# A change to a kernel

A Trainium2 kernel in Tile. Each change is traced through the code before it is run; then its result is given, and at the end why.

## The inputs

From the reference program:

~~~python
D_MODEL = 2048
BATCH = 1
SEQ = 256
DEPTH = 2
N_A = DEPTH // 2
N_B = DEPTH - N_A
POOL_WINDOWS = (2, 4, 8, 16)
N_POOL_GROUPS = len(POOL_WINDOWS)
POOL_GROUP = D_MODEL // N_POOL_GROUPS
N_DIFF_HEADS = D_MODEL // 256
DIFF_HEAD_DIM = D_MODEL // N_DIFF_HEADS // 2
V_HEAD_DIM = 2 * DIFF_HEAD_DIM
ROT_DIM = DIFF_HEAD_DIM // 4
ROPE_THETA = 500000.0
Q_BLOCK = 128
D_FF = -(-8 * D_MODEL // (3 * 256)) * 256
EPS = 1e-6
kernel_name = "yoco_pool_diffattn_hybrid"
_drawn_inputs = setup_inputs
def setup_inputs(seed: int = 0) -> dict:
    key = jax.random.key(seed)
    ks = jax.random.split(key, 20)
    f32 = jnp.float32
    D = D_MODEL
    def gain(k, shape):
        return 1.0 + 0.05 * jax.random.normal(k, shape, f32)
    return {
        "x": jax.random.normal(ks[0], (BATCH, SEQ, D), f32),
        "norm_mix_pre": gain(ks[1], (DEPTH, D)),
        "norm_mix_post": gain(ks[2], (DEPTH, D)),
        "norm_ffn_pre": gain(ks[3], (DEPTH, D)),
        "norm_ffn_post": gain(ks[4], (DEPTH, D)),
        "w_pool": jax.random.normal(ks[5], (N_A, N_POOL_GROUPS, POOL_GROUP, POOL_GROUP), f32) * POOL_GROUP ** -0.5,
        "pool_scale": 1.0 + 0.1 * jax.random.normal(ks[6], (N_A, D), f32),
        "kv_norm": gain(ks[7], (D,)),
        "w_kv": jax.random.normal(ks[8], (D, 2 * D), f32) * D ** -0.5,
        "w_q": jax.random.normal(ks[9], (N_B, D, D), f32) * D ** -0.5,
        "lambda_q1": 0.1 * jax.random.normal(ks[10], (N_B, DIFF_HEAD_DIM), f32),
        "lambda_k1": 0.1 * jax.random.normal(ks[11], (N_B, DIFF_HEAD_DIM), f32),
        "lambda_q2": 0.1 * jax.random.normal(ks[12], (N_B, DIFF_HEAD_DIM), f32),
        "lambda_k2": 0.1 * jax.random.normal(ks[13], (N_B, DIFF_HEAD_DIM), f32),
        "subln_gain": gain(ks[14], (N_B, V_HEAD_DIM)),
        "w_o": jax.random.normal(ks[15], (N_B, D, D), f32) * D ** -0.5,
        "w_ffn_gate": jax.random.normal(ks[16], (DEPTH, D, D_FF), f32) * D ** -0.5,
        "w_ffn_up": jax.random.normal(ks[17], (DEPTH, D, D_FF), f32) * D ** -0.5,
        "w_ffn_down": jax.random.normal(ks[18], (DEPTH, D_FF, D), f32) * D_FF ** -0.5,
    }
def setup_inputs(seed=0):
    import zlib
    import numpy as np
    out = dict(_drawn_inputs(seed))
    spreads = {}
    factors = {}
    for name, (base, spread) in spreads.items():
        noise = np.random.default_rng([zlib.crc32(name.encode()), seed]).standard_normal(out[name].shape)
        drawn = base * np.exp(spread * noise) if base else spread * noise
        out[name] = __import__('jax').numpy.asarray(drawn.astype(out[name].dtype))
    for name, factor in factors.items():
        out[name] = (out[name] * factor).astype(out[name].dtype)
    return out
~~~

## The kernel

This version passes the check below.

~~~python
import math
from contextlib import ExitStack
import numpy as np
import concourse.bass as bass
import concourse.tile as tile
from concourse import mybir
from concourse.masks import make_identity
from concourse._compat import with_exitstack
F32 = mybir.dt.float32
F32R = mybir.dt.float32r
I32 = mybir.dt.int32
AF = mybir.ActivationFunctionType
ALU = mybir.AluOpType
AX = mybir.AxisListType
PSUM = bass.MemoryType.PSUM
P = 128
D = 2048
S = 256
NT = D // P
DFF = 5632
FT = DFF // P
NH = 8
HD = 128
VD = 256
ROT = 32
CB = 512
KC = 2
AHEAD = 3
WINDOWS = (2, 4, 8, 16)
EPS = 1e-6
SPAN = 144
LAMBDA_INIT = 0.8 - 0.6 * math.exp(-0.3 * 1)
SCALE = HD ** -0.5
MASKED = -1e30
LAM = 5 * NT + 2
NCOL = LAM + 4
RSQRT_SEED = float(0x5F3759DF)
@with_exitstack
def yoco_kernel(ctx: ExitStack, tc: tile.TileContext, ins, out):
    nc = tc.nc
    const = ctx.enter_context(tc.tile_pool(name="const", bufs=1))
    hlp = ctx.enter_context(tc.tile_pool(name="hlp", bufs=70))
    wp = ctx.enter_context(tc.tile_pool(name="wp", bufs=3))
    tmp = ctx.enter_context(tc.tile_pool(name="tmp", bufs=2))
    tiny = ctx.enter_context(tc.tile_pool(name="tiny", bufs=2))
    psm = ctx.enter_context(tc.tile_pool(name="psm", bufs=6, space=PSUM))
    pss = ctx.enter_context(tc.tile_pool(name="pss", bufs=2, space=PSUM))
    count = [0]
    def uid(s):
        count[0] += 1
        return f"{s}_{count[0]}"
    def slot(dtype=F32):
        return hlp.tile([P, 512], dtype, tag="hl", name=uid("hl"))
    def bank():
        return psm.tile([P, 512], F32, tag="mm", name=uid("mm"))
    def side():
        return pss.tile([P, 512], F32, tag="ms", name=uid("ms"))
    def half(tag="h", bufs=8):
        return tmp.tile([P, 256], F32, tag=tag, name=uid(tag), bufs=bufs)
    def small(n, tag, dtype=F32, bufs=2):
        return tiny.tile([P, n], dtype, tag=tag, name=uid(tag), bufs=bufs)
    xrow = [[slot() for _ in range(4)] for _ in range(2)]
    x_in = ins["x"][0]
    for c in range(4):
        for tb in range(2):
            nc.sync.dma_start(xrow[tb][c], x_in[tb * P:(tb + 1) * P, c * CB:(c + 1) * CB])
    band = []
    for i in range(2):
        band.append(slot()[:, :2 * (SPAN + 16)].rearrange("p (g u) -> p g u", g=2))
        nc.sync.dma_start(band[i], ins["band"][:, 2 * i:2 * i + 2, :])
    cols = const.tile([P, NCOL], F32, name="cols")
    nc.gpsimd.dma_start(cols, ins["cols"])
    ident = const.tile([P, P], F32, name="ident")
    make_identity(nc, ident)
    ones = const.tile([P, P], F32, name="ones")
    nc.gpsimd.memset(ones, 1.0)
    eps = const.tile([P, 1], F32, name="eps")
    nc.vector.memset(eps, EPS)
    mask = const.tile([P, 2 * P], F32, name="mask")
    nc.gpsimd.memset(mask, 0.0)
    nc.gpsimd.affine_select(
        out=mask[:, P:], in_=mask[:, P:], compare_op=ALU.is_ge, fill=MASKED,
        base=0, pattern=[[-1, P]], channel_multiplier=1,
    )
    specs = []
    def add_block(w, rows, c0):
        for r in range(0, rows, KC * P):
            specs.append(w[r:r + KC * P, c0:c0 + CB].rearrange("(kt p) n -> p kt n", p=P))
    for g in range(4):
        add_block(ins["w_pool"][0, g], CB, 0)
    def add_ffn(l):
        for b in range(DFF // CB):
            add_block(ins["w_ffn_gate"][l], D, b * CB)
            add_block(ins["w_ffn_up"][l], D, b * CB)
        for b in range(4):
            add_block(ins["w_ffn_down"][l], DFF, b * CB)
    add_ffn(0)
    for b in range(4):
        add_block(ins["w_kv"], D, b * CB)
    for b in range(4):
        add_block(ins["w_q"][0], D, b * CB)
    for b in range(4):
        add_block(ins["w_kv"], D, D + b * CB)
    for b in range(4):
        add_block(ins["w_o"][0], D, b * CB)
    add_ffn(1)
    ready = []
    loaded = []
    def load_weights(upto):
        while len(loaded) < min(upto, len(specs)):
            raw = wp.tile([P, KC, CB], F32, tag="wr", name=uid("wr"), bufs=4)
            nc.sync.dma_start(raw, specs[len(loaded)])
            loaded.append(raw)
    gate = [None, None]
    def behind(i, ins):
        if gate[i] is not None:
            tc.add_manual_dep(
                ins.ins, gate[i].ins.name,
                mybir.DependencyInfo(mybir.DependencyClass.NoSync, mybir.DependencyReason.DATA), reason="queue")
    def stage_weights(upto):
        while len(ready) < min(upto, len(specs)):
            i = len(ready)
            load_weights(i + 1)
            src = loaded[i]
            loaded[i] = None
            wh = wp.tile([P, KC, CB], F32R, tag="wh", name=uid("wh"), bufs=AHEAD + 1)
            wl = wp.tile([P, KC, CB], F32R, tag="wl", name=uid("wl"), bufs=AHEAD + 1)
            behind(0, nc.scalar.copy(wh, src))
            behind(1, nc.vector.tensor_tensor(out=wl, in0=src, in1=wh.bitcast(F32), op=ALU.subtract))
            ready.append((wh, wl))
            load_weights(i + 3)
    used = [0]
    def take_weights():
        i = used[0]
        used[0] += 1
        got = ready[i]
        ready[i] = None
        return got
    def next_weights():
        stage_weights(used[0] + 1 + AHEAD)
        return take_weights()
    later = []
    def run_later(n=1):
        for _ in range(min(n, len(later))):
            later.pop(0)()
    def block_t(xs, feed=None):
        ps = [bank() for _ in range(4)]
        last = len(xs) - 1
        for k0 in range(0, len(xs), KC):
            if feed is not None:
                feed(k0)
            wh, wl = next_weights()
            for n in range(4):
                cols = slice(n * P, (n + 1) * P)
                for j in range(KC):
                    k = k0 + j
                    nc.tensor.matmul(ps[n], wh[:, j, cols], xs[k], start=(k == 0), stop=False)
                    nc.tensor.matmul(ps[n][:, S:], wl[:, j, cols], xs[k][:, :S], start=False, stop=(k == last))
            run_later()
        return ps
    def block_r(xs, done, feed=None, tail=0):
        ps = [bank() for _ in range(2)]
        end = len(xs) - 1
        def product(tb, k0, w):
            hi = slice(tb * P, (tb + 1) * P)
            lo = slice(S + tb * P, S + (tb + 1) * P)
            for j in range(KC):
                k = k0 + j
                nc.tensor.matmul(ps[tb], xs[k][:, hi], w[0][:, j, :], start=(k == 0), stop=False)
                nc.tensor.matmul(ps[tb], xs[k][:, hi], w[1][:, j, :], start=False, stop=False)
                nc.tensor.matmul(ps[tb], xs[k][:, lo], w[0][:, j, :], start=False, stop=(k == end))
        tail *= KC
        for k0 in range(0, len(xs) - tail, KC):
            if feed is not None:
                feed(k0)
            w = next_weights()
            for tb in range(2):
                product(tb, k0, w)
            run_later()
        if tail:
            k1 = len(xs) - tail
            ws = []
            stage_weights(used[0] + AHEAD + 1)
            for k0 in range(k1, len(xs), KC):
                if feed is not None:
                    feed(k0)
                ws.append(take_weights())
                product(0, k0, ws[-1])
            done(0, ps[0])
            for i, w in enumerate(ws):
                product(1, k1 + i * KC, w)
            done(1, ps[1])
        else:
            for tb in range(2):
                done(tb, ps[tb])
    def collect(ps, dst):
        s = half()
        nc.scalar.copy(s, ps[:, S:])
        nc.vector.tensor_tensor(out=dst, in0=ps[:, :S], in1=s, op=ALU.add)
    def split(dst, src, gain):
        hi, lo = dst[:, :S], dst[:, S:]
        if gain is None:
            i0 = nc.scalar.copy(hi, src)
            i1 = nc.vector.tensor_tensor(out=lo, in0=src, in1=hi.bitcast(F32), op=ALU.subtract)
        else:
            i0 = nc.scalar.mul(hi, src, gain)
            i1 = nc.vector.scalar_tensor_tensor(
                out=lo, in0=src, scalar=gain, in1=hi.bitcast(F32), op0=ALU.mult, op1=ALU.subtract)
        return i0, i1
    def rsqrt(src, scale, base=None, first=False):
        n = src.shape[1]
        a = small(n, "rs_a")
        if base is None:
            nc.vector.tensor_scalar(out=a, in0=src, scalar1=scale, scalar2=EPS, op0=ALU.mult, op1=ALU.add)
        else:
            nc.vector.scalar_tensor_tensor(out=a, in0=src, scalar=scale, in1=base, op0=ALU.mult, op1=ALU.add)
        sd = small(n, "rs_sd")
        i0 = nc.scalar.activation(sd, src, AF.Sqrt, bias=eps if base is None else base, scale=scale)
        y = small(n, "rs_y")
        nc.vector.reciprocal(y, sd)
        y2 = small(n, "rs_y2")
        nc.vector.tensor_tensor(out=y2, in0=y, in1=y, op=ALU.mult)
        u = small(n, "rs_u")
        nc.vector.scalar_tensor_tensor(out=u, in0=y2, scalar=-0.5, in1=a, op0=ALU.mult, op1=ALU.mult)
        r = small(n, "rs_r", bufs=8)
        i1 = nc.vector.scalar_tensor_tensor(out=r, in0=u, scalar=1.5, in1=y, op0=ALU.add, op1=ALU.mult)
        if first:
            gate[:] = [i0, i1]
        return r
    def spread(r):
        dg = half()
        for tb in range(2):
            nc.vector.tensor_scalar(
                out=dg[:, tb * P:(tb + 1) * P], in0=ident, scalar1=r[tb], scalar2=None, op0=ALU.mult)
        ps = side()
        nc.tensor.matmul(ps[:, :S], ones, dg, start=True, stop=True)
        return ps[:, :S]
    def gain_at(c0):
        return lambda k: cols[:, c0 + k:c0 + k + 1]
    mix_pre = [gain_at(0), gain_at(NT)]
    ffn_pre = [gain_at(2 * NT), gain_at(3 * NT)]
    kv_gain = gain_at(4 * NT)
    lam_p = small(2, "lam_p")
    for i in range(2):
        nc.vector.tensor_tensor(
            out=lam_p[:, i:i + 1], in0=cols[:, LAM + 2 * i:LAM + 2 * i + 1],
            in1=cols[:, LAM + 2 * i + 1:LAM + 2 * i + 2], op=ALU.mult)
    ps = side()
    nc.tensor.matmul(ps[:, 0:2], ones, lam_p, start=True, stop=True)
    lam_e = small(2, "lam_e")
    nc.scalar.activation(lam_e, ps[:, 0:2], AF.Exp)
    neg_lam = const.tile([P, 1], F32, name="neg_lam")
    nc.vector.tensor_tensor(out=neg_lam, in0=lam_e[:, 1:2], in1=lam_e[:, 0:1], op=ALU.subtract)
    nc.vector.tensor_scalar(out=neg_lam, in0=neg_lam, scalar1=-LAMBDA_INIT, scalar2=None, op0=ALU.add)
    nc.scalar.activation(small(2, "warm"), lam_e, AF.Sqrt)
    subln = const.tile([P, 2], F32, name="subln")
    nc.vector.tensor_scalar(out=subln, in0=cols[:, 5 * NT:5 * NT + 2], scalar1=1.0 - LAMBDA_INIT, scalar2=None, op0=ALU.mult)
    def on_rows(v):
        rows = [slot() for _ in range(4)]
        def load(c):
            nc.sync.dma_start(rows[c], v[c * CB:(c + 1) * CB].partition_broadcast(P))
        return rows, [lambda c=c: load(c) for c in range(4)]
    def mean_rsqrt(ss, first=False):
        ms = small(1, "ms")
        nc.vector.tensor_reduce(out=ms, in_=ss, axis=AX.X, op=ALU.add)
        return rsqrt(ms, 1.0 / D, None, first)
    def square(src, total):
        nc.scalar.activation(slot(), src, AF.Square, accum_out=total)
    def sums():
        return [small(4, "ss", bufs=4) for _ in range(2)]
    ss = sums()
    for c in range(4):
        square(xrow[0][c], ss[0][:, c:c + 1])
        nc.vector.scalar_tensor_tensor(
            out=slot(), in0=xrow[1][c], scalar=1.0, in1=xrow[1][c], op0=ALU.mult, op1=ALU.mult,
            accum_out=ss[1][:, c:c + 1])
    r = [mean_rsqrt(ss[tb], True) for tb in range(2)]
    bs0, bs1 = [], []
    for i in range(2):
        b0 = slot()[:, :2 * SPAN].rearrange("p (g u) -> p g u", g=2)
        b1 = slot()[:, :2 * P].rearrange("p (g u) -> p g u", g=2)
        nc.vector.tensor_scalar(
            out=b0[:, :, :16], in0=band[i][:, :, SPAN:], scalar1=r[0], scalar2=None, op0=ALU.mult)
        nc.vector.tensor_scalar(
            out=b0[:, :, 16:], in0=band[i][:, :, 16:SPAN], scalar1=r[0], scalar2=None, op0=ALU.mult)
        i1 = nc.vector.tensor_scalar(
            out=b1, in0=band[i][:, :, :P], scalar1=r[1], scalar2=None, op0=ALU.mult)
        if i == 0:
            gate[1] = i1
        bs0 += [b0[:, 0, :], b0[:, 1, :]]
        bs1 += [b1[:, 0, :], b1[:, 1, :]]
    stage_weights(1)
    scale_rows, loads = on_rows(ins["pool_scale"][0])
    post_rows, more = on_rows(ins["norm_mix_post"][0])
    xs = [slot(F32R) for _ in range(NT)]
    def windows(k):
        g = k // 4
        ps = side()
        sl = slice((k % 4) * P, (k % 4 + 1) * P)
        nc.tensor.matmul(
            ps[:, :SPAN], xrow[0][g][:, sl], bs0[g], start=True, stop=False, skip_group_check=True)
        nc.tensor.matmul(
            ps[:, P:S], xrow[1][g][:, sl], bs1[g], start=False, stop=True, skip_group_check=True)
        ins = split(xs[k], ps[:, :S], mix_pre[0](k))
        if k == 1:
            gate[:] = ins
    def add(m, r, tb, c, sl=slice(0, CB)):
        return nc.vector.scalar_tensor_tensor(
            out=xrow[tb][c][:, sl], in0=m[tb][c][:, sl], scalar=r[tb],
            in1=xrow[tb][c][:, sl], op0=ALU.mult, op1=ALU.add)
    def residual(m, r, rest, gain, keep=None):
        xs = [slot(F32R) for _ in range(NT)]
        done = [0, 0]
        def turn(i):
            ps = side()
            for j in range(2):
                k = 2 * i + j
                for tb in range(2):
                    nc.tensor.transpose(
                        out=ps[:, j * S + tb * P:j * S + (tb + 1) * P],
                        in_=xrow[tb][k // 4][:, (k % 4) * P:(k % 4 + 1) * P], identity=ident)
            for j in range(2):
                ins = split(xs[2 * i + j], ps[:, j * S:(j + 1) * S], gain(2 * i + j))
            if i == 0:
                gate[:] = ins
            if keep is not None:
                nc.vector.tensor_copy(keep[i], ps)
        def feed(k0):
            while done[1] < min(NT // 2, k0 // 2 + 2):
                i = done[1]
                while done[0] < min(NT // 2, i + 3 if i else 1):
                    j = done[0]
                    for tb in range(2):
                        piece = slice(j % 2 * 256, (j % 2 + 1) * 256)
                        if tb == 1:
                            add(m, r, tb, j // 2, piece)
                        elif j >= 2:
                            behind(1, add(m, r, tb, j // 2, piece))
                    done[0] += 1
                turn(i)
                while rest:
                    behind(1, rest.pop(0)())
                done[1] += 1
        ss2 = sums()
        r_row = half("r_row", 1)
        r_col = []
        def squares(c):
            for tb in range(2):
                square(xrow[tb][c], ss2[tb][:, c:c + 1])
        later[:0] = [lambda: None] + [lambda c=c: squares(c) for c in range(4)] + [
            lambda: r_col.extend(mean_rsqrt(ss2[tb]) for tb in range(2)),
            lambda: nc.scalar.copy(r_row, spread(r_col)),
        ]
        return xs, feed, r_row, r_col
    def project(blocks, gain_rows, scale_rows=None, feed=None, tail=2, ready=None):
        m = [[slot() for _ in range(4)] for _ in range(2)]
        ss = sums()
        r = [None, None]
        base = [None, None]
        rest = []
        def finish(c, tb, ps):
            src = ps
            if scale_rows is not None:
                src = m[tb][c]
                nc.vector.tensor_tensor(out=src, in0=ps, in1=scale_rows[c], op=ALU.mult)
            square(src, ss[tb][:, c:c + 1])
            if c == 2:
                base[tb] = small(1, "base")
                nc.vector.tensor_reduce(out=base[tb], in_=ss[tb][:, :3], axis=AX.X, op=ALU.add)
                nc.vector.tensor_scalar(
                    out=base[tb], in0=base[tb], scalar1=1.0 / D, scalar2=EPS, op0=ALU.mult, op1=ALU.add)
                nc.scalar.activation(small(1, "warm"), base[tb], AF.Sqrt)
            if c == 3:
                r[tb] = rsqrt(ss[tb][:, 3:], 1.0 / D, base[tb], True)
                rest.append(lambda: nc.vector.tensor_tensor(out=m[tb][c], in0=src, in1=gain_rows[c], op=ALU.mult))
                if ready is not None:
                    ready(tb, m, r, rest)
                elif tb == 0:
                    add(m, r, 0, 0)
            else:
                nc.vector.tensor_tensor(out=m[tb][c], in0=src, in1=gain_rows[c], op=ALU.mult)
        for c in range(4):
            block_r(blocks[c], lambda tb, ps: finish(c, tb, ps), feed and (lambda k0: feed(c, k0)),
                    tail if c == 3 else 0)
        return m, r, rest
    fed = [0]
    def feed_windows(g, k0):
        if k0 == 0:
            loads[g]()
            more[g]()
        while fed[0] < min(NT, 4 * g + k0 + 4):
            windows(fed[0])
            fed[0] += 1
    m, r, rest = project([xs[4 * g:4 * g + 4] for g in range(4)], post_rows, scale_rows, feed_windows)
    def hidden(xs, feed, r_row):
        hs = []
        for b in range(DFF // CB):
            ps = block_t(xs, feed if b == 0 else None)
            gates = []
            for n in range(4):
                gates.append(half("gr", 5))
                collect(ps[n], gates[n])
            for t in gates:
                nc.vector.tensor_tensor(out=t, in0=t, in1=r_row, op=ALU.mult)
                s = half()
                nc.scalar.activation(s, t, AF.Sigmoid)
                nc.vector.tensor_tensor(out=t, in0=t, in1=r_row, op=ALU.mult)
                nc.vector.tensor_tensor(out=t, in0=t, in1=s, op=ALU.mult)
            ps = block_t(xs)
            up = []
            for n in range(4):
                up.append(half())
                collect(ps[n], up[n])
            for n in range(4):
                nc.vector.tensor_tensor(out=up[n], in0=up[n], in1=gates[n], op=ALU.mult)
                h = slot(F32R)
                split(h, up[n], None)
                hs.append(h)
        return hs
    xs, feed, r_row, _ = residual(m, r, rest, ffn_pre[0])
    hs = hidden(xs, feed, r_row)
    post_rows, later[:0] = on_rows(ins["norm_ffn_post"][0])
    m, r, rest = project([hs] * 4, post_rows)
    xt = [slot() for _ in range(NT // 2)]
    xs, feed, r_row, r_col = residual(m, r, rest, kv_gain, xt)
    xq = [slot(F32R) for _ in range(NT)]
    for k in range(NT):
        later.append(lambda k=k: split(xq[k], xt[k // 2][:, (k % 2) * S:(k % 2 + 1) * S], mix_pre[1](k)))
    rope_c, rope_s = slot()[:ROT], slot()[:ROT]
    nc.scalar.dma_start(rope_c, ins["rope_c"].rearrange("p a b -> p (a b)"))
    nc.scalar.dma_start(rope_s, ins["rope_s"].rearrange("p a b -> p (a b)"))
    def heads(ps):
        pair = slot()
        for j in range(2):
            t = half()
            collect(ps[j], t)
            nc.vector.tensor_tensor(out=pair[:, j * S:(j + 1) * S], in0=t, in1=r_row, op=ALU.mult)
        top = pair[:ROT, :]
        sw = slot()[:ROT]
        nc.vector.stream_shuffle(sw, top, mask=[(i + ROT // 2) % ROT for i in range(ROT)])
        nc.vector.tensor_tensor(out=sw, in0=sw, in1=rope_s, op=ALU.mult)
        nc.vector.tensor_tensor(out=top, in0=top, in1=rope_c, op=ALU.mult)
        nc.vector.tensor_tensor(out=top, in0=top, in1=sw, op=ALU.add)
        return pair
    keys = []
    for b in range(4):
        ps = block_t(xs, feed if b == 0 else None)
        for i in range(2):
            keys.append(heads(ps[2 * i:2 * i + 2]))
    attn = [None] * NH
    def softmax(h, q):
        k = keys[h]
        at = []
        for qb in range(2):
            nk = (qb + 1) * P
            sc_ps = side()
            for j in range(2):
                nc.tensor.matmul(
                    sc_ps[:, j * nk:(j + 1) * nk], q[:, j * S + qb * P:j * S + (qb + 1) * P],
                    k[:, j * S:j * S + nk], start=True, stop=True)
            sc = slot()
            sc3 = sc[:, :2 * nk].rearrange("p (j k) -> p j k", j=2)
            nc.vector.scalar_tensor_tensor(
                out=sc3, in0=sc_ps[:, :2 * nk].rearrange("p (j k) -> p j k", j=2), scalar=SCALE,
                in1=mask[:, 2 * P - nk:].unsqueeze(1).to_broadcast([P, 2, nk]), op0=ALU.mult, op1=ALU.add)
            top = small(2, "sm_max")
            nc.vector.tensor_reduce(out=top, in_=sc3, axis=AX.X, op=ALU.max, negate=True)
            tot = small(2, "sm_sum")
            for j in range(2):
                nc.scalar.activation(
                    sc3[:, j, :], sc3[:, j, :], AF.Exp, bias=top[:, j:j + 1], accum_out=tot[:, j:j + 1])
            rec = small(2, "sm_rec")
            nc.vector.reciprocal(rec, tot)
            nc.vector.tensor_tensor(out=rec[:, 1:2], in0=rec[:, 1:2], in1=neg_lam, op=ALU.mult)
            a = half()
            nc.vector.tensor_scalar(
                out=a[:, :nk], in0=sc3[:, 0, :], scalar1=rec[:, 0:1], scalar2=None, op0=ALU.mult)
            nc.vector.scalar_tensor_tensor(
                out=a[:, :nk], in0=sc3[:, 1, :], scalar=rec[:, 1:2], in1=a[:, :nk], op0=ALU.mult, op1=ALU.add)
            at.append(a)
        attn[h] = at
    a_t = [None] * NH
    def turn(h):
        at = attn[h]
        ps = side()
        for i, (qb, kb) in enumerate(((0, 0), (1, 0), (1, 1))):
            nc.tensor.transpose(
                out=ps[:, i * P:(i + 1) * P], in_=at[qb][:, kb * P:(kb + 1) * P], identity=ident)
        a_t[h] = slot()
        nc.scalar.copy(a_t[h][:, :3 * P], ps[:, :3 * P])
    for b in range(4):
        ps = block_t(xq)
        for i in range(2):
            h = 2 * b + i
            q = heads(ps[2 * i:2 * i + 2])
            later.append(lambda h=h, q=q: softmax(h, q))
        later.append(lambda: None)
        for i in range(2):
            later.append(lambda h=2 * b + i: turn(h))
    xo = [slot(F32R) for _ in range(NT)]
    o_row = [None] * NH
    def values(h, v):
        hc = slice((h % 2) * VD, (h % 2 + 1) * VD)
        a = a_t[h]
        ps = side()
        nc.tensor.matmul(ps[:, :VD], a[:, 0:P], v[0][:, hc], start=True, stop=True)
        nc.tensor.matmul(ps[:, VD:], a[:, P:2 * P], v[0][:, hc], start=True, stop=False)
        nc.tensor.matmul(ps[:, VD:], a[:, 2 * P:3 * P], v[1][:, hc], start=False, stop=True)
        so = small(2, "o_ss")
        for qb in range(2):
            j = half()
            nc.scalar.activation(j, ps[:, qb * VD:(qb + 1) * VD], AF.Square, accum_out=so[:, qb:qb + 1])
        r = rsqrt(so, 1.0 / VD)
        o = o_row[h] = slot()
        for qb in range(2):
            nc.scalar.mul(o[:, qb * VD:(qb + 1) * VD], ps[:, qb * VD:(qb + 1) * VD], r[:, qb:qb + 1])
    def outputs(h):
        o = o_row[h]
        ps = side()
        for vb in range(2):
            for qb in range(2):
                nc.tensor.transpose(
                    out=ps[:, vb * S + qb * P:vb * S + (qb + 1) * P],
                    in_=o[:, qb * VD + vb * P:qb * VD + (vb + 1) * P], identity=ident)
        for vb in range(2):
            split(xo[2 * h + vb], ps[:, vb * S:(vb + 1) * S], subln[:, vb:vb + 1])
    post_rows, loads = on_rows(ins["norm_mix_post"][1])
    later.extend(loads)
    for b in range(4):
        v = [slot() for _ in range(2)]
        block_r(xs, lambda tb, ps: nc.scalar.mul(v[tb], ps, r_col[tb]))
        for i in range(2):
            later.append(lambda h=2 * b + i, v=v: values(h, v))
        later.append(lambda: None)
        for i in range(2):
            later.append(lambda h=2 * b + i: outputs(h))
    m, r, rest = project([xo] * 4, post_rows)
    xs, feed, r_row, _ = residual(m, r, rest, ffn_pre[1])
    hs = hidden(xs, feed, r_row)
    def store(tb, m, r, rest):
        for c in range(4):
            if c == 3:
                rest.pop()()
            add(m, r, tb, c)
            nc.sync.dma_start(out[0, tb * P:(tb + 1) * P, c * CB:(c + 1) * CB], xrow[tb][c])
    post_rows, later[:0] = on_rows(ins["norm_ffn_post"][1])
    project([hs] * 4, post_rows, tail=AHEAD + 1, ready=store)
_ROWS = ["norm_mix_post", "norm_ffn_post", "pool_scale"]
_COLS = [
    "norm_mix_pre", "norm_ffn_pre", "kv_norm", "subln_gain", "lambda_q1", "lambda_k1", "lambda_q2", "lambda_k2",
]
_WEIGHTS = ["w_pool", "w_kv", "w_q", "w_o", "w_ffn_gate", "w_ffn_up", "w_ffn_down"]
def _tables():
    t = np.arange(P)[:, None]
    u = np.arange(SPAN)[None, :]
    band = np.zeros((P, 4, SPAN), np.float32)
    band0 = np.zeros((P, 4, 16), np.float32)
    for g, w in enumerate(WINDOWS):
        inside = (u >= t) & (u < t + w)
        one = (u == t).astype(np.float32)
        band[:, g] = inside / np.float32(w) - one
        n = np.minimum(u + 1, w).astype(np.float32)
        band0[:, g] = (inside / n - one)[:, :16]
    half = ROT // 2
    inv = np.float32(500000.0) ** (-np.arange(0, ROT, 2, dtype=np.float32) / np.float32(ROT))
    ang = np.arange(S, dtype=np.float32)[:, None] * inv[None, :].astype(np.float32)
    c, s = np.cos(ang).T.astype(np.float32), np.sin(ang).T.astype(np.float32)
    rope_c = np.concatenate([c, c], 0)
    rope_s = np.concatenate([-s, s], 0)
    assert rope_c.shape == (2 * half, S)
    return {
        "band": np.concatenate([band, band0], axis=2),
        "rope_c": np.stack([rope_c, rope_c], 1),
        "rope_s": np.stack([rope_s, rope_s], 1),
    }
def kernel(**inputs):
    import concourse.bacc as bacc
    from concourse.bass_utils import run_bass_kernel_spmd
    nc = bacc.Bacc("TRN2", target_bir_lowering=False, num_devices=1)
    arrays, aps = {}, {}
    given = {n: inputs[n] for n in ["x"] + _ROWS + _WEIGHTS}
    given["cols"] = np.concatenate([np.asarray(inputs[n]).reshape(-1, P) for n in _COLS]).T
    for name, a in {**given, **_tables()}.items():
        a = np.ascontiguousarray(a)
        arrays[f"in_{name}"] = a
        aps[name] = nc.dram_tensor(f"in_{name}", a.shape, mybir.dt.from_np(a.dtype), kind="ExternalInput").ap()
    out = nc.dram_tensor("out_0", (1, S, D), F32, kind="ExternalOutput").ap()
    with tile.TileContext(nc) as tc:
        yoco_kernel(tc, aps, out)
    r = run_bass_kernel_spmd(nc, [arrays], core_ids=[0])
    return r.results[0]["out_0"]
~~~

## The check

Each version is built for the chip and then run in the instruction-level simulator with its race detector on. The run must end, and the outputs must be finite and agree with the reference within bounds. A version can fail by a data race, a semaphore race, a deadlock, NaN or inf, wrong values, a read of memory that it has not written, or a refusal by the build. The simulator fills memory that was never written with NaN and refuses most reads of bytes that still belong to an earlier tile. Tile gives a tile its slot at its first write; tiles of one tag take their slots in the order in which the code first writes them, while other ready work may be reordered; a deadlock over slots is found when the kernel is built.

## Change 1, to the kernel above

~~~diff
--- before.py
+++ after.py
@@ -140,6 +140,8 @@
         stage_weights(used[0] + 1 + AHEAD)
         return take_weights()
     later = []
+    def nothing():
+        pass
     def run_later(n=1):
         for _ in range(min(n, len(later))):
             later.pop(0)()
@@ -310,7 +312,7 @@
             in1=xrow[tb][c][:, sl], op0=ALU.mult, op1=ALU.add)
     def residual(m, r, rest, gain, keep=None):
         xs = [slot(F32R) for _ in range(NT)]
-        done = [0, 0]
+        done = [0]
         def turn(i):
             ps = side()
             for j in range(2):
@@ -326,28 +328,27 @@
             if keep is not None:
                 nc.vector.tensor_copy(keep[i], ps)
         def feed(k0):
-            while done[1] < min(NT // 2, k0 // 2 + 2):
-                i = done[1]
-                while done[0] < min(NT // 2, i + 3 if i else 1):
-                    j = done[0]
-                    for tb in range(2):
-                        piece = slice(j % 2 * 256, (j % 2 + 1) * 256)
-                        if tb == 1:
-                            add(m, r, tb, j // 2, piece)
-                        elif j >= 2:
-                            behind(1, add(m, r, tb, j // 2, piece))
-                    done[0] += 1
+            while done[0] < min(NT // 2, k0 // 2 + 2):
+                i = done[0]
+                if i == 0:
+                    add(m, r, 1, 0, slice(0, 256))
+                elif i == 1:
+                    add(m, r, 1, 0, slice(256, 512))
+                if i in (1, 3, 5):
+                    c = (i + 1) // 2
+                    behind(1, add(m, r, 0, c))
+                    add(m, r, 1, c)
                 turn(i)
-                while rest:
+                if i in (1, 2):
                     behind(1, rest.pop(0)())
-                done[1] += 1
+                done[0] += 1
         ss2 = sums()
         r_row = half("r_row", 1)
         r_col = []
         def squares(c):
             for tb in range(2):
                 square(xrow[tb][c], ss2[tb][:, c:c + 1])
-        later[:0] = [lambda: None] + [lambda c=c: squares(c) for c in range(4)] + [
+        later[:0] = [nothing, nothing] + [f for c in range(4) for f in (lambda c=c: squares(c), nothing)] + [
             lambda: r_col.extend(mean_rsqrt(ss2[tb]) for tb in range(2)),
             lambda: nc.scalar.copy(r_row, spread(r_col)),
         ]
@@ -494,7 +495,7 @@
             h = 2 * b + i
             q = heads(ps[2 * i:2 * i + 2])
             later.append(lambda h=h, q=q: softmax(h, q))
-        later.append(lambda: None)
+        later.append(nothing)
         for i in range(2):
             later.append(lambda h=2 * b + i: turn(h))
     xo = [slot(F32R) for _ in range(NT)]
@@ -531,7 +532,7 @@
         block_r(xs, lambda tb, ps: nc.scalar.mul(v[tb], ps, r_col[tb]))
         for i in range(2):
             later.append(lambda h=2 * b + i, v=v: values(h, v))
-        later.append(lambda: None)
+        later.append(nothing)
         for i in range(2):
             later.append(lambda h=2 * b + i: outputs(h))
     m, r, rest = project([xo] * 4, post_rows)
~~~

### Trace

**Step 1. The hunks in order.**
- Hunk 1 adds `def nothing(): pass`. It touches no tile.
- Hunk 2 changes `done = [0, 0]` to `done = [0]` in `residual`.
- Hunk 3a rewrites `feed`: when `add` updates `xrow[tb][c]` from `m[tb][c]`, and when the `rest` lambdas write `m[tb][3]`.
- Hunk 3b lengthens the `later` list in `residual`. It moves `squares(c)` (into `ss2`), the `r_col.extend` entry and the copy into `r_row` (tag "r_row", bufs 1).
- Hunks 4 and 5 replace `lambda: None` with `nothing`.

**Step 2. Hunks 1, 4, 5.** `nothing` emits no instruction, and neither did `lambda: None`. List lengths there are unchanged.

**Step 3. When each turn runs.** `block_t` loops `k0` = 0, 2, …, 14, which is 8 trips. Each trip calls `feed(k0)` first and `run_later()` last. The bound is `min(NT // 2, k0 // 2 + 2)`.
- k0=0 runs i = 0, 1.
- k0=2 runs i=2, and k0=6 runs i=4.
- k0=12 runs i=7, and k0=14 runs none.

`turn(i)` transposes `xrow[tb][k // 4]` for k = 2i, 2i+1. That is block c = i//2, columns (i%2)·256 to (i%2)·256+256.

**Step 4. Is each piece of `xrow` added once, before its transpose?**
- `xrow[0][0]` is added in `finish` by `add(m, r, 0, 0)`, as before.
- i=0: `add(m, r, 1, 0, slice(0, 256))`, then `turn(0)` reads columns 0:256 of c=0.
- i=1: `slice(256, 512)` of `xrow[1][0]`, then c=1 whole for both tb. `turn(1)` reads columns 256:512 of c=0.
- i=2: `turn(2)` reads c=1, added at i=1.
- i=3: c=2 is added, ahead of turns 4 and 5.
- i=5: c=3 is added, ahead of turns 6 and 7.

All eight blocks get exactly one add, each before the transpose that reads it.

**Step 5. Is `m[tb][3]` written before its add?** `finish` at c==3 appends one lambda per tb, so `rest` holds 2 entries. `if i in (1, 2): behind(1, rest.pop(0)())` pops tb=0 after `turn(1)` and tb=1 after `turn(2)`. Both come before the read at i=5. The lambdas read `src`, which is either a PSUM bank of `block_r` or `m[tb][c]`. Two such banks plus four of `block_t` make 6, the `bufs` of `psm`. The second pop falls in trip k0=2, still within the first `block_t`, so the six slots suffice.

**Step 6. The `behind(1, …)` edges.** At i=1 `gate[1]` is the split instruction set by `gate[:] = ins` in `turn(0)`. It is traced earlier and is on VectorE. The edges point backwards in trace order and form no cycle.

**Step 7. Position of the `later` entries.** The old list had 1 + 4 + 2 = 7 entries. It drained within the 8 trips of the first `block_t`, with the `r_row` copy at trip 7. The new list has 2 + 8 + 2 = 12 entries, one popped per trip:
- trips 1, 2: `nothing`
- trip 3 (k0=4): `squares(0)`; trip 5 (k0=8): `squares(1)`; trip 7 (k0=12): `squares(2)`
- trips 4, 6, 8: `nothing`
- left over after 8 trips: `squares(3)`, `nothing`, `r_col.extend(...)`, `nc.scalar.copy(r_row, spread(r_col))`

The squares follow their adds: c=0 and c=1 at k0=0, c=2 at k0=4 (i=3), c=3 at k0=8 (i=5). That part closes. The `r_row` copy is entry 12, so it is traced at trip 4 of the next block that calls `run_later`.

**Step 8. Who reads `r_row` first?** In the first `hidden`, b=0:
- `ps = block_t(xs, feed if b == 0 else None)` pops entries 1 to 8. `later` was empty before this `residual`, since the first `project` added nothing.
- The `collect` calls fill `gates`.
- `nc.vector.tensor_tensor(out=t, in0=t, in1=r_row, op=ALU.mult)` is then traced for each of 4 gates, twice each.
- Only after that does `ps = block_t(xs)` for the up projection pop entries 9 to 12.

The only writer of `r_row` is `nc.scalar.copy(r_row, spread(r_col))`, entry 12. The 8 reads for b=0 are traced before it. Dependencies follow trace order, so these reads do not wait on the copy. The copy is instead ordered behind them as a write after a read. `r_row = half("r_row", 1)` is a fresh `[128, 256]` fp32 tile, and no line has written it when the first gate multiply reads it.

**Step 9. How that surfaces.** A tile gets its slot at its first write, and here the first access is a read. The first `residual` is the first user of the tag "r_row", so its bytes were never written under this name. The simulator fills unwritten memory with NaN and refuses bytes that belong to an earlier tile. What the builder does with a tile read before any write is not among the printed lines, and the Trainium skill does not say. If the read ran unchecked, NaN would enter `gates`, then `hs[0:4]`, then every output row through the down projection.

**Step 10. The other two calls of `residual`.**
- Second call: `later` is empty, because the 4 loads drained during `project([hs] * 4, ...)`. The 12 entries go in front of 16 `xq` splits. The key loop at b=0 runs 8 trips, then `heads` reads `in1=r_row` before entry 12. With bufs 1 the slot holds the first call's `r_row`, an earlier tile.
- The 28 entries drain in 32 key trips, so `xq` is complete before `block_t(xq)`. `r_col` is filled at trip 11, long before `r_col[tb]` is indexed in the value loop, so no Python error arises.
- Third call: `hidden` repeats step 8 on a third `r_row` tile.

**Step 11. Space and legality.** No tile is added. The whole-block adds use the same instruction and SBUF operands as `add(m, r, 0, 0)`. `xrow` slots are held throughout, so the later squares add only short-lived "hl" scratch slots.

**Step 12. Forecast.** The new `feed` is sound (steps 3 to 6). The longer `later` list pushes the only write of `r_row` to entry 12, while the first `block_t` pops 8. The gate multiply in the first `hidden` therefore reads `r_row` before anything has written it, on every schedule. The same fault recurs in `heads` and in the last `hidden`. The check should stop at that read of unwritten memory. A build refusal of a tile with no prior write, or NaN spreading to the output, are the less likely forms of the same fault.

Verdict before the run: it reads memory that it has not written, or goes out of bounds (chance of passing: 2 in 100).

### Result

The version read memory that it had not written, or went out of bounds.

~~~text
RuntimeError: Attempt to read data for sbuf tensor r_row_175_555 (id: 162) accessed memory that's uninitialized
~~~

## Trying a fix

Steps 7 and 8 found this: the message's uninitialized sbuf tensor `r_row_175_555` bears the name of `r_row`, whose only write is entry 12 while the first `block_t` pops 8. Dropping the four interleaved `nothing` entries makes the copy entry 8, for all three `residual` calls.

~~~diff
--- before.py
+++ after.py
@@ -349,5 +349,5 @@
             for tb in range(2):
                 square(xrow[tb][c], ss2[tb][:, c:c + 1])
-        later[:0] = [nothing, nothing] + [f for c in range(4) for f in (lambda c=c: squares(c), nothing)] + [
+        later[:0] = [nothing, nothing] + [lambda c=c: squares(c) for c in range(4)] + [
             lambda: r_col.extend(mean_rsqrt(ss2[tb]) for tb in range(2)),
             lambda: nc.scalar.copy(r_row, spread(r_col)),
~~~

The list now has 2 + 4 + 2 = 8 entries, so the copy is traced in trip 8, before any gate multiply or `heads`. The squares run in trips 3 to 6, after their adds in trips 1, 1, 3 and 5. The second call's 24 entries fit its 32 key trips. No tile is added. The remaining risk is a PSUM ordering fault in the new `feed` that the early stop hid, which the counts make unlikely. Chance of passing: 93 in 100.

The patched version passed the check.

The run confirms that eight entries put the `r_row` copy ahead of its reads; the patched version was not run on a chip. This cures the fault in the gate multiplies and covers `heads` and the last `hidden` through the shared list. It gives up the alternating `nothing` entries, so the squares again take consecutive trips, one later than before the change. The copy now sits at trip 8, with no trip to spare.

## Why change 1 failed

The rule comes from the code: `run_later()` pops one `later` entry per trip, and an entry's instructions are traced only when it is popped. A tile's writer in that list must therefore be popped before the tile's first reader is traced. In the kernel before the change the gate multiply was safe because the copy, at entry 7, fell within the 8 trips of the gate `block_t`.

A chip would be harmed too, since the gates would be scaled by whatever those SBUF bytes held (not run).

The trace in hindsight. Steps 7 and 8 decided it, and their counts hold. Step 9 left open how the builder treats a tile read before any write; the result settles that the build went through and the simulator stopped at the read, ahead of any NaN check. Step 8's claim that the copy is ordered behind the reads is not tested by the message. Step 4's closing sentence is loose: `xrow[1][0]` gets two adds, one for each half, so it is each column, not each block, that is covered by exactly one add. The repeats named in step 10 were not reached in the failing run; the patched version has the copy traced before the reads there too, and its pass bears out the new `feed` together with the shorter list.

To carry over. When a change adds or moves entries in a deferred list that a loop pops once per trip, or changes the number of trips, count the position of each tile's writer against the number of pops that occur before that tile's first reader is traced. Repeat the count at every call site of the function that fills the list.
